# Stick-breaking attention: causal mask moved into the score matmul, second sigmoid kept in PSUM, PSUM banks assigned by name, splits moved to GpSimd

A Trainium2 kernel in Tile, reviewed for correctness before it was run.

## The reference

~~~python
import jax, jax.numpy as jnp
from jax import lax
import numpy as np
D_MODEL = 1024
BATCH = 1
SEQ = 1024
DEPTH = 2
CHUNK = 64
Q_BLOCK = 128
NORM_EPS = 1e-6
SB_HEADS = 8
SB_HEAD_DIM = 64
SB_WIDTH = SB_HEADS * SB_HEAD_DIM
POOL_WINDOWS = (2, 4, 8, 16)
POOL_GROUPS = len(POOL_WINDOWS)
POOL_WIDTH = D_MODEL - SB_WIDTH
POOL_GROUP_DIM = POOL_WIDTH // POOL_GROUPS
EVEN_IN_WIDTH = 3 * SB_WIDTH + POOL_WIDTH
EVEN_MIX_WIDTH = SB_WIDTH + POOL_WIDTH
GLA_HEADS = 4
GLA_KEY_WIDTH = D_MODEL // 2
GLA_VALUE_WIDTH = D_MODEL
GLA_KEY_DIM = GLA_KEY_WIDTH // GLA_HEADS
GLA_VALUE_DIM = GLA_VALUE_WIDTH // GLA_HEADS
GLA_GATE_RANK = 16
GLA_TAU = 16.0
ODD_IN_WIDTH = 2 * GLA_KEY_WIDTH + 2 * GLA_VALUE_WIDTH + GLA_GATE_RANK
FFN_HIDDEN = 2816
CONV_WIDTH = 3
N_EVEN = (DEPTH + 1) // 2
N_ODD = DEPTH // 2
kernel_name = "hybrid_stickbreak_pool_gla_convffn"
def rms_norm(x, gain):
    xf = x.astype(jnp.float32)
    y = xf * lax.rsqrt(jnp.mean(xf * xf, axis=-1, keepdims=True) + NORM_EPS)
    return (y * gain.astype(jnp.float32)).astype(x.dtype)
def stick_breaking_attention(q, k, v):
    b, s, h, dh = q.shape
    qh = jnp.transpose(q, (0, 2, 1, 3))
    kh = jnp.transpose(k, (0, 2, 1, 3))
    vh = jnp.transpose(v, (0, 2, 1, 3))
    scale = dh ** -0.5
    key_pos = jnp.arange(s)
    def block(i):
        start = i * Q_BLOCK
        q_blk = lax.dynamic_slice_in_dim(qh, start, Q_BLOCK, axis=2)
        z = jnp.einsum('bhqd,bhkd->bhqk', q_blk, kh,
                       preferred_element_type=jnp.float32) * scale
        q_pos = start + jnp.arange(Q_BLOCK)
        visible = key_pos[None, :] < q_pos[:, None]
        log_fail = jnp.where(visible, jax.nn.log_sigmoid(-z), 0.0)
        cum_rev = lax.cumsum(log_fail, axis=3, reverse=True)
        later = jnp.concatenate([cum_rev[..., 1:], jnp.zeros_like(cum_rev[..., :1])], axis=-1)
        weights = jnp.where(visible, jnp.exp(jax.nn.log_sigmoid(z) + later), 0.0)
        return jnp.einsum('bhqk,bhkd->bhqd', weights.astype(vh.dtype), vh)
    out = lax.map(block, jnp.arange(s // Q_BLOCK))
    return jnp.transpose(out, (1, 0, 3, 2, 4)).reshape(b, s, h * dh)
def multiscale_pool(xb, pool_w, pool_scale):
    b, s, _ = xb.shape
    groups = xb.reshape(b, s, POOL_GROUPS, POOL_GROUP_DIM)
    prefix = jnp.cumsum(groups.astype(jnp.float32), axis=1)
    prefix = jnp.pad(prefix, ((0, 0), (1, 0), (0, 0), (0, 0)))
    pos = jnp.arange(1, s + 1, dtype=jnp.float32)
    outs = []
    for g, w in enumerate(POOL_WINDOWS):
        pg = jnp.pad(prefix[:, :, g], ((0, 0), (w - 1, 0), (0, 0)))
        window_sum = pg[:, w:] - pg[:, :s]
        count = jnp.minimum(pos, float(w))[None, :, None]
        pooled = window_sum / count - groups[:, :, g].astype(jnp.float32)
        outs.append(jnp.einsum('bsc,cd->bsd', pooled.astype(xb.dtype), pool_w[g]))
    return jnp.concatenate(outs, axis=-1) * pool_scale
def gated_linear_attention(q, k, v, log_alpha):
    b, s, h, dk = q.shape
    dv = v.shape[-1]
    n = s // CHUNK
    def chunks(t):
        return jnp.moveaxis(t.reshape(b, n, CHUNK, h, t.shape[-1]), 1, 0)
    qc = chunks(q.astype(jnp.float32))
    kc = chunks(k.astype(jnp.float32))
    vc = chunks(v.astype(jnp.float32))
    cum = jnp.cumsum(chunks(log_alpha), axis=2)
    total = cum[:, :, -1]
    k_dec = kc * jnp.exp(total[:, :, None] - cum)
    chunk_decay = jnp.exp(total)
    def step(state, inp):
        q_c, k_c, v_c, decay_c = inp
        state = decay_c[..., None] * state + jnp.einsum('bchk,bchv->bhkv', k_c, v_c)
        return state, jnp.einsum('bchk,bhkv->bchv', q_c, state)
    state0 = jnp.zeros((b, h, dk, dv), jnp.float32)
    _, out = lax.scan(step, state0, (qc, k_dec, vc, chunk_decay))
    return jnp.moveaxis(out, 0, 1).reshape(b, s, h, dv)
def even_mixer(h, w_in, q_gain, k_gain, pool_w, pool_scale, w_out):
    b, s, _ = h.shape
    proj = h @ w_in
    q, k, v, xb = jnp.split(proj, [SB_WIDTH, 2 * SB_WIDTH, 3 * SB_WIDTH], axis=-1)
    q = rms_norm(q.reshape(b, s, SB_HEADS, SB_HEAD_DIM), q_gain)
    k = rms_norm(k.reshape(b, s, SB_HEADS, SB_HEAD_DIM), k_gain)
    v = v.reshape(b, s, SB_HEADS, SB_HEAD_DIM)
    o_a = stick_breaking_attention(q, k, v)
    o_b = multiscale_pool(xb, pool_w, pool_scale)
    return jnp.concatenate([o_a.astype(h.dtype), o_b.astype(h.dtype)], axis=-1) @ w_out
def odd_mixer(h, w_in, w_a2, b_a, o_gain, w_out):
    b, s, _ = h.shape
    proj = h @ w_in
    q, k, v, r, a_low = jnp.split(
        proj, [GLA_KEY_WIDTH, 2 * GLA_KEY_WIDTH, 2 * GLA_KEY_WIDTH + GLA_VALUE_WIDTH,
               2 * GLA_KEY_WIDTH + 2 * GLA_VALUE_WIDTH], axis=-1)
    q = q.reshape(b, s, GLA_HEADS, GLA_KEY_DIM) * (GLA_KEY_DIM ** -0.5)
    k = k.reshape(b, s, GLA_HEADS, GLA_KEY_DIM)
    v = v.reshape(b, s, GLA_HEADS, GLA_VALUE_DIM)
    gate_logit = (a_low @ w_a2 + b_a).astype(jnp.float32).reshape(b, s, GLA_HEADS, GLA_KEY_DIM)
    log_alpha = jax.nn.log_sigmoid(gate_logit) / GLA_TAU
    o = gated_linear_attention(q, k, v, log_alpha)
    o = rms_norm(o, o_gain).reshape(b, s, GLA_VALUE_WIDTH).astype(h.dtype)
    return (o * jax.nn.silu(r)) @ w_out
def conv_ffn(h, w_up, conv_w, conv_b, w_down):
    s = h.shape[1]
    u = h @ w_up
    up = jnp.pad(u, ((0, 0), (CONV_WIDTH - 1, 0), (0, 0)))
    conv = conv_b
    for j in range(CONV_WIDTH):
        conv = conv + conv_w[j] * up[:, j:j + s]
    a, g = jnp.split(conv, 2, axis=-1)
    return (jax.nn.silu(a) * g) @ w_down
def setup_inputs(seed: int = 0) -> dict:
    key = jax.random.key(seed)
    ks = jax.random.split(key, 20)
    f32 = jnp.float32
    def nrm(k, shape, scale):
        return jax.random.normal(k, shape, f32) * scale
    return {
        "x": nrm(ks[0], (BATCH, SEQ, D_MODEL), 1.0),
        "mix_norm_even": 1.0 + nrm(ks[1], (N_EVEN, D_MODEL), 0.02),
        "w_in_even": nrm(ks[2], (N_EVEN, D_MODEL, EVEN_IN_WIDTH), D_MODEL ** -0.5),
        "sb_q_gain": 1.0 + nrm(ks[3], (N_EVEN, SB_HEAD_DIM), 0.02),
        "sb_k_gain": 1.0 + nrm(ks[4], (N_EVEN, SB_HEAD_DIM), 0.02),
        "pool_w": nrm(ks[5], (N_EVEN, POOL_GROUPS, POOL_GROUP_DIM, POOL_GROUP_DIM), POOL_GROUP_DIM ** -0.5),
        "pool_scale": 1.0 + nrm(ks[6], (N_EVEN, POOL_WIDTH), 0.1),
        "w_out_even": nrm(ks[7], (N_EVEN, EVEN_MIX_WIDTH, D_MODEL), EVEN_MIX_WIDTH ** -0.5),
        "mix_norm_odd": 1.0 + nrm(ks[8], (N_ODD, D_MODEL), 0.02),
        "w_in_odd": nrm(ks[9], (N_ODD, D_MODEL, ODD_IN_WIDTH), D_MODEL ** -0.5),
        "gla_w_a2": nrm(ks[10], (N_ODD, GLA_GATE_RANK, GLA_KEY_WIDTH), GLA_GATE_RANK ** -0.5),
        "gla_b_a": nrm(ks[11], (N_ODD, GLA_KEY_WIDTH), 0.01),
        "gla_o_gain": 1.0 + nrm(ks[12], (N_ODD, GLA_VALUE_DIM), 0.02),
        "w_out_odd": nrm(ks[13], (N_ODD, GLA_VALUE_WIDTH, D_MODEL), GLA_VALUE_WIDTH ** -0.5),
        "ffn_norm": 1.0 + nrm(ks[14], (DEPTH, D_MODEL), 0.02),
        "ffn_w_up": nrm(ks[15], (DEPTH, D_MODEL, 2 * FFN_HIDDEN), D_MODEL ** -0.5),
        "ffn_conv_w": nrm(ks[16], (DEPTH, CONV_WIDTH, 2 * FFN_HIDDEN), CONV_WIDTH ** -0.5),
        "ffn_conv_b": nrm(ks[17], (DEPTH, 2 * FFN_HIDDEN), 0.01),
        "ffn_w_down": nrm(ks[18], (DEPTH, FFN_HIDDEN, D_MODEL), FFN_HIDDEN ** -0.5),
    }
def reference(x, mix_norm_even, w_in_even, sb_q_gain, sb_k_gain, pool_w, pool_scale, w_out_even,
              mix_norm_odd, w_in_odd, gla_w_a2, gla_b_a, gla_o_gain, w_out_odd,
              ffn_norm, ffn_w_up, ffn_conv_w, ffn_conv_b, ffn_w_down):
    for layer in range(DEPTH):
        if layer % 2 == 0:
            i = layer // 2
            x = x + even_mixer(rms_norm(x, mix_norm_even[i]), w_in_even[i], sb_q_gain[i],
                               sb_k_gain[i], pool_w[i], pool_scale[i], w_out_even[i])
        else:
            i = layer // 2
            x = x + odd_mixer(rms_norm(x, mix_norm_odd[i]), w_in_odd[i], gla_w_a2[i],
                              gla_b_a[i], gla_o_gain[i], w_out_odd[i])
        x = x + conv_ffn(rms_norm(x, ffn_norm[layer]), ffn_w_up[layer], ffn_conv_w[layer],
                         ffn_conv_b[layer], ffn_w_down[layer])
    return x
_drawn_inputs = setup_inputs
def setup_inputs(seed=0):
    import zlib
    import numpy as np
    out = dict(_drawn_inputs(seed))
    spreads = {}
    factors = {'mix_norm_even': 2.816,
     'sb_q_gain': 8.0,
     'sb_k_gain': 8.0,
     'mix_norm_odd': 3.473,
     'gla_b_a': 22.145,
     'gla_o_gain': 21.871,
     'ffn_norm': 2.878,
     'ffn_conv_b': 6.012}
    for name, (base, spread) in spreads.items():
        noise = np.random.default_rng([zlib.crc32(name.encode()), seed]).standard_normal(out[name].shape)
        drawn = base * np.exp(spread * noise) if base else spread * noise
        out[name] = __import__('jax').numpy.asarray(drawn.astype(out[name].dtype))
    for name, factor in factors.items():
        out[name] = (out[name] * factor).astype(out[name].dtype)
    return out
~~~

## The kernel before

This version passed the check below.

Parts that the change does not touch are left out, as marked.

~~~python
import itertools
from contextlib import ExitStack
import numpy as np
import concourse.bass as bass
import concourse.tile as tile
from concourse import mybir
from concourse.masks import make_identity
from concourse._compat import with_exitstack
F32 = mybir.dt.float32
R32 = mybir.dt.float32r
AF = mybir.ActivationFunctionType
ALU = mybir.AluOpType
P = 128
T = 1024
D = 1024
KT = D // P
NT = T // P
EPS = 1e-6
HEADS = 8
HD = 64
NPAIR = HEADS // 2
POOLG = 4
HALO = 16
GH = 4
GDK = 128
GDV = 256
RANK = 16
NCH = T // 64
TAU = 16.0
FH = 2816
FT = FH // P
FGROUP = 2
C_MIXE = 0
C_FFN0 = 8
C_MIXO = 16
C_FFN1 = 24
C_QG = 32
C_KG = 33
C_PS = 34
C_BA = 38
C_OG = 42
C_CONV = 44
NPAR = C_CONV + 2 * 4 * 2 * FT
@with_exitstack
def trunk_kernel(
    ctx: ExitStack,
    tc: tile.TileContext,
    xT: bass.AP,
# ... lines 49 to 64 left out
    wdn: bass.AP,
    yT: bass.AP,
):
    nc = tc.nc
    V, S, G, PE = nc.vector, nc.scalar, nc.gpsimd, nc.tensor
    PSUM = bass.MemoryType.PSUM
    ctx.enter_context(tc.manual_schedule(engines={mybir.EngineType.PE}))
    const = ctx.enter_context(tc.tile_pool(name="const", bufs=1))
    wpool = ctx.enter_context(tc.tile_pool(name="wpool", bufs=2))
    hpool = ctx.enter_context(tc.tile_pool(name="hpool", bufs=16))
    small = ctx.enter_context(tc.tile_pool(name="small", bufs=2))
    xpool = ctx.enter_context(tc.tile_pool(name="xpool", bufs=11))
    psum = ctx.enter_context(tc.tile_pool(name="psum", bufs=2, space=PSUM))
    dram = ctx.enter_context(tc.tile_pool(name="dram", bufs=1, space=bass.MemoryType.DRAM))
    def slot(dtype, name):
        return xpool.tile([P, T], dtype, tag="x", name=name)
    def bank(tag):
        return psum.tile([P, 512], F32, tag=tag, name=tag)
    HALVES = [slice(0, 512), slice(512, 1024)]
    ORDER = [0, 4, 1, 5, 2, 6, 3, 7]
    def load_split(src, pool=None, tags=("whi", "wlo", "wraw"), eng=None, nb=2, raw=None, parts=None):
        n = src.shape[1]
        pool = pool or wpool
        if raw is None:
            raw = (pool if len(tags) > 2 else wpool).tile([P, n], F32, tag=tags[2] if len(tags) > 2 else "wraw",
                                                      name="wraw", bufs=2 if "draw" in tags else 1)
        hi = pool.tile([P, n], R32, tag=tags[0], name="whi", bufs=nb)
        lo = pool.tile([P, n], R32, tag=tags[1], name="wlo", bufs=nb)
        def part(cs):
            nc.sync.dma_start(raw[:, cs], src[:, cs])
            S.copy(hi[:, cs], raw[:, cs])
            (eng or V).tensor_tensor(lo[:, cs], raw[:, cs], hi[:, cs].bitcast(F32), op=ALU.subtract)
        if parts is not None:
            parts.extend(lambda cs=cs: part(cs) for cs in HALVES)
        else:
            part(slice(0, n))
        return hi, lo
    def mm3(out, w, a, first, last):
        (wh, wl), (ah, al) = w, a
        n = len(out)
        for i in range(n):
            PE.matmul(out[i], wh, ah[i], start=first, stop=False)
        for i in range(n):
            PE.matmul(out[i], wh, al[i], start=False, stop=False)
        for i in range(n):
            PE.matmul(out[i], wl, ah[i], start=False, stop=last)
    def halves(t):
        return [t[:, cs] for cs in HALVES]
    def run(*gens):
        for g in gens:
            for _ in g:
                pass
    class Filler:
        def __init__(self):
            self.gens, self.debt = [], 0.0
        def add(self, *gens):
            self.gens += gens
        def fill(self, us):
            self.debt += us
            while self.gens and self.debt > 0:
                try:
                    c = next(self.gens[0])
                except StopIteration:
                    self.gens.pop(0)
                    continue
                if c is None:
                    return
                self.debt -= c
            if not self.gens:
                self.debt = 0.0
        def drain(self, others=()):
            others = list(others)
            for g in self.gens:
                for c in g:
                    while c is None and others:
                        try:
                            if next(others[0]) is not None:
                                break
                        except StopIteration:
                            others.pop(0)
            self.gens, self.debt = [], 0.0
    def linear(src, h, evac, tag, ks=None, eng=None, hook=None, late=None):
        w = load_split(src, eng=eng) if not isinstance(src, tuple) else src
        ks = ks or list(range(KT))
        ps = [bank(tag), bank(tag)]
        for n, k in enumerate(ks):
            if hook and n in hook:
# ... lines 152 to 155 left out
            yield 1.3
        if late is not None:
            late.append(lambda: [evac(cs, p) for cs, p in zip(HALVES, ps)])
            return
        for cs, p in zip(HALVES, ps):
            evac(cs, p)
    def linear_h(src, h, evac, ks=None, eng=None, tag="lin"):
        w = load_split(src, eng=eng)
        ks = ks or list(range(KT))
        for cs in HALVES:
            ps = bank(tag)
            for n, k in enumerate(ks):
                sl = slice(n * P, (n + 1) * P)
# ... lines 169 to 172 left out
    class Norm:
        def __init__(self, gain_col, acc_tile, sq_tile, add_eng=None):
            self.col, self.acc_tile, self.sq_tile = gain_col, acc_tile, sq_tile
            self.h, self.add_eng = [], add_eng
        def add(self, x, parts=None):
            k = len(self.h)
            hi = hpool.tile([P, T], R32, tag="h", name="h_hi")
            lo = hpool.tile([P, T], R32, tag="h", name="h_lo")
            g = pcol(self.col + k)
            for cs in parts or [slice(0, T)]:
                S.activation(hi[:, cs], x[:, cs], AF.Copy, scale=g)
                V.scalar_tensor_tensor(lo[:, cs], x[:, cs], g, hi[:, cs].bitcast(F32), op0=ALU.mult,
                                       op1=ALU.subtract)
            self.h.append((hi, lo))
            if k == 0:
                self.acc = self.acc_tile()
                S.activation(self.acc, x, AF.Square)
                return
            sq = self.sq_tile()
            S.activation(sq, x, AF.Square)
            (self.add_eng or (V if k == KT - 1 else G)).tensor_tensor(self.acc, self.acc, sq, op=ALU.add)
        def stats(self, tag):
            st = bank(tag)
            for j in range(NT):
                PE.matmul(st[:, 2 * j:2 * j + 2], self.acc[:, j * P:(j + 1) * P], ones[:, 0:2],
                          start=True, stop=True, skip_group_check=True)
            rt = small.tile([P, NT], F32, tag="rt", name="rt")
            S.activation(rt, st[:, 0:2 * NT].rearrange("p (j c) -> p j c", c=2)[:, :, 0],
                         AF.Sqrt, scale=1.0 / D, bias=epsc)
            V.reciprocal(rstd_tok, rt)
            self.dg = self.sq_tile()
            V.tensor_tensor(self.dg.rearrange("p (j m) -> p j m", m=P),
                            ident.unsqueeze(1).to_broadcast([P, NT, P]),
                            rstd_tok.unsqueeze(2).to_broadcast([P, NT, P]), op=ALU.mult)
        def spread(self, tags):
            for cs in HALVES:
                bc = bank(next(tags))
                PE.matmul(bc, ones, self.dg[:, cs], start=True, stop=True)
                S.copy(rstd_bc[:, cs], bc)
    class NormBlocks(Norm):
        def __init__(self, layer, gain_col, acc_tile, sq_tile):
# ... lines 214 to 216 left out
        def block(self, src, g=None):
            t = hpool.tile([P, T], R32, tag="h", name="blk")
            hi, lo = t[:, 0:512], t[:, 512:T]
            S.activation(hi, src, AF.Copy, scale=g)
            V.scalar_tensor_tensor(lo, src, g, hi.bitcast(F32), op0=ALU.mult, op1=ALU.subtract)
            return t
        def add(self, m, x):
            xs[m] = dram.tile([P, T], F32, tag=f"xs{self.layer}_{m}", name="xs")
            nc.sync.dma_start(xs[m], x)
            g = pcol(self.col + m)
            if m < KT // 2:
                self.b11.append(self.block(x[:, 0:512], g))
# ... lines 229 to 236 left out
            else:
                sq = self.sq_tile()
                S.activation(sq, x, AF.Square)
                (V if self.n == KT else G).tensor_tensor(self.acc, self.acc, sq, op=ALU.add)
            S.activation(x, x, AF.Copy, scale=g)
    prm = const.tile([P, NPAR], F32, name="prm")
    nc.sync.dma_start(prm[:, 0:C_CONV], par[:, 0:C_CONV])
    cntc = const.tile([P, 4, 16], F32, name="cntc")
    ident = const.tile([P, P], F32, name="ident")
    make_identity(nc, ident)
    ones = const.tile([P, P], F32, name="ones")
    G.memset(ones, 1.0)
    epsc = const.tile([P, 1], F32, name="epsc")
    G.memset(epsc, EPS)
    ind2 = const.tile([P, 2], F32, name="ind2")
    G.memset(ind2, 0.0)
    G.memset(ind2[0:64, 0:1], 1.0)
    G.memset(ind2[64:128, 1:2], 1.0)
    rstd_bc = const.tile([P, T], F32, name="rstd_bc")
    rstd_tok = const.tile([P, NT], F32, name="rstd_tok")
    def pcol(c):
        return prm[:, c:c + 1]
    ev = ExitStack()
    ep = ev.enter_context(tc.tile_pool(name="even", bufs=2, reuse_waits="tile"))
    def etile(tag, dtype=F32, n=T, bufs=2):
        return ep.tile([P, n], dtype, tag=tag, name=tag, bufs=bufs)
    norm = Norm(C_MIXE, lambda: slot(F32, "nacc"), lambda: etile("kl"), V)
    for k in range(KT):
        xt = slot(F32, "xt")
        if k == 0:
            pq, pk = [], []
            w_q0 = load_split(wqk[0], eng=G, parts=pq)
            w_k0 = load_split(wqk[NPAIR], eng=G, raw=etile("kg", F32, T, 1), parts=pk)
            for cs, p in zip(HALVES, (pq, pk)):
                nc.sync.dma_start(xt[:, cs], xT[0:P, cs])
                p[0]()
            pq[1]()
            pk[1]()
        else:
# ... lines 276 to 279 left out
    h = norm.h
    vt = [None] * NPAIR
    def values(half):
        wt = [load_split(wv[half, c], ep if half == 0 else None, ("ath", "atl") if half == 0 else ("whi", "wlo"))
              for c in range(2)]
        for pp in range(2):
            vt[2 * half + pp] = [slot(R32, "vt") for _ in range(2)]
        for j in range(NT):
            ps = bank("lin")[:, 0:256]
            for k in range(KT):
                wh, wl = wt[k // 4]
                sl = slice((k % 4) * 256, (k % 4 + 1) * 256)
                ts_ = slice(j * P, (j + 1) * P)
                mm_h, mm_l = h[k][0][:, ts_], h[k][1][:, ts_]
                PE.matmul(ps, mm_h, wh[:, sl], start=k == 0, stop=False)
                PE.matmul(ps, mm_h, wl[:, sl], start=False, stop=False)
                PE.matmul(ps, mm_l, wh[:, sl], start=False, stop=k == KT - 1)
                yield 0.325
            rs = rstd_tok[:, j:j + 1]
            for pp in range(2):
                dst = vt[2 * half + pp][j // 4].rearrange("p (j h t d) -> p j h t d", j=4, h=2, t=2)[:, j % 4]
                src = ps[:, pp * P:(pp + 1) * P].rearrange("p (h d) -> p h d", h=2)
                S.activation(dst[:, :, 0, :], src, AF.Copy, scale=rs)
                V.scalar_tensor_tensor(dst[:, :, 1, :], src, rs, dst[:, :, 0, :].bitcast(F32),
                                       op0=ALU.mult, op1=ALU.subtract)
    rows = [(slice(64 * a, 64 * a + 64), slice(64 - 64 * a, 128 - 64 * a)) for a in range(2)]
    preps = {}
    W1, W2, W3, W4, W5 = 5, 4, 3, 3, 4
    def qk_prep(p, start=None):
        qg = slot(F32, "qg")
        sc = small.tile([P, 2, NT, 2], F32, tag="sc", name="sc")
        sqs = {}
        def square(i, cs, ps):
            sqs[i, cs.start] = sq = etile("sq", F32, 512, 2)
            S.activation(sq, ps, AF.Square)
        def stats(i):
            st = bank("d")
            for j in range(NT):
                sq = sqs[i, 512 * (j // 4)]
                PE.matmul(st[:, 2 * j:2 * j + 2], sq[:, (j % 4) * P:(j % 4 + 1) * P], ind2,
                          start=True, stop=True, skip_group_check=True)
            rb = rstd_tok.unsqueeze(2).to_broadcast([P, NT, 2])
            V.tensor_tensor(sc[:, i], st[:, 0:16].rearrange("p (j c) -> p j c", c=2), rb, op=ALU.mult)
            V.tensor_tensor(sc[:, i], sc[:, i], rb, op=ALU.mult)
        def q_evac(cs, ps):
            S.activation(qg[:, cs], ps, AF.Copy, scale=pcol(C_QG))
            square(0, cs, ps)
        kg = etile("kg", F32, T, 1)
        def k_evac(cs, ps):
            S.activation(kg[:, cs], ps, AF.Copy, scale=pcol(C_KG))
            square(1, cs, ps)
        if start is not None:
            yield from start(q_evac, k_evac)
            stats(0)
            yield 1.7
            yield None
        else:
            yield from linear_h(wqk[p], h, q_evac, eng=G)
            for _ in range(W1):
                yield None
            stats(0)
            yield 1.7
            yield from linear_h(wqk[NPAIR + p], h, k_evac, eng=G)
            for _ in range(W2):
                yield None
        stats(1)
        yield 1.7
        sf = sc.rearrange("p a j c -> p (a j c)")
        S.activation(sf, sf, AF.Sqrt, scale=1.0 / HD, bias=epsc)
        V.reciprocal(sf, sf)
        V.tensor_tensor(sc, sc, rstd_tok.unsqueeze(1).unsqueeze(3).to_broadcast([P, 2, NT, 2]), op=ALU.mult)
        qsc = small.tile([P, 2, NT * 2], F32, tag="qsc", name="qsc", bufs=3)
        V.tensor_scalar_mul(qsc[:, 0], sf[:, 0:16], HD ** -0.5)
        V.tensor_scalar_mul(qsc[:, 1], sf[:, 0:16], -(HD ** -0.5))
        yield None
        yield None
        rks = []
        for i in range(2):
            rk = etile("sq", F32, 512, 2)
            V.tensor_copy(rk.rearrange("p (j h d) -> p j h d", j=4, h=2),
                          sc[:, 1, 4 * i:4 * i + 4].unsqueeze(3).to_broadcast([P, 4, 2, HD]))
            rks.append(rk)
        for _ in range(W3):
            yield None
        for i, cs in enumerate(HALVES):
            bc = bank("d")
            for j in range(4):
                PE.transpose(bc[:, j * P:(j + 1) * P], rks[i][:, j * P:(j + 1) * P], ident)
            V.tensor_tensor(kg[:, cs], kg[:, cs], bc, op=ALU.mult)
        yield 1.7
        preps[p] = qg, kg, qsc
        if p == 0:
            stack(p, 0)
        yield None
    heads = {}
    def stack(p, a):
        qg, kg, qsc = preps[p]
        qs, kh, kl = etile("qs", R32), etile("kh", R32), etile("kl", R32)
        r, o = rows[a]
        S.copy(kh[r], kg[r])
        S.copy(qs[r], qg[r])
        V.tensor_sub(kl[r], kg[r], kh[r].bitcast(F32))
        V.tensor_sub(qs[o], qg[r], qs[r].bitcast(F32))
        G.tensor_scalar(kh[o], kh[r].bitcast(F32), 1.0, 0.0, op0=ALU.mult, op1=ALU.add)
        G.tensor_scalar(kl[o], kl[r].bitcast(F32), 1.0, 0.0, op0=ALU.mult, op1=ALU.add)
        heads[p, a] = qs, kh, kl, qsc
    o_a = [None] * NPAIR
    o_b = [None] * POOLG
    o_d = {}
    SPILL = 2
    def pool_in(g):
        ob = o_b[g] = slot(F32, "o_b")
        yield from linear_h(wxb[g], h, lambda cs, ps: V.tensor_tensor(
            ob[:, cs], ps, rstd_bc[:, cs], op=ALU.mult), eng=G)
        w = 2 << g
        pooled = []
        for i in (1, 0):
            b0 = (512 - 16) * i
            n = 512 + 16 * i
            cur = ob[:, b0:b0 + n]
            for s in range(g + 1):
                d = 1 << s
                nx = etile("pw", F32, 528)
                if i == 0:
                    G.tensor_scalar(nx[:, 0:d], cur[:, 0:d], 1.0, 0.0, op0=ALU.mult, op1=ALU.add)
# ... lines 405 to 407 left out
                cur = nx
            if i == 0:
                G.tensor_tensor(cur[:, 0:16], cur[:, 0:16], cntc[:, g], op=ALU.mult)
            cs = HALVES[i]
            V.scalar_tensor_tensor(ob[:, cs], cur[:, n - 512:n], 1.0 / w, ob[:, cs],
                                   op0=ALU.mult, op1=ALU.subtract)
    def pool_out(g):
        ob = o_b[g]
        gh, gl = load_split(poolw[g], ep, ("gh", "gl"), nb=1)
        for cs in HALVES:
            ph, pl = etile("ph", R32, 512, 1), etile("pl", R32, 512, 1)
            S.copy(ph, ob[:, cs])
            V.tensor_sub(pl, ob[:, cs], ph.bitcast(F32))
            for _ in range(W4):
                yield None
            po = bank("lin")
            mm3([po], (gh, gl), ([ph], [pl]), True, True)
            S.activation(ob[:, cs], po, AF.Copy, scale=pcol(C_PS + g))
            yield 0.65
        if g < SPILL:
            o_d[g] = dram.tile([P, T], F32, tag=f"ob{g}", name="ob")
            nc.sync.dma_start(o_d[g], ob)
    mix = [None] * KT
    x = [None] * KT
    first, last = [4, 5, 6, 0, 1, 2], [7, 3]
    def split_h(k):
        if k - NPAIR in o_d:
            return load_split(o_d[k - NPAIR], hpool, ("h", "h"), nb=16)
        src = o_a[k] if k < NPAIR else o_b[k - NPAIR]
        mh = hpool.tile([P, T], R32, tag="h", name="mh")
        ml = hpool.tile([P, T], R32, tag="h", name="ml")
        S.copy(mh, src)
        V.tensor_sub(ml, src, mh.bitcast(F32))
        return mh, ml
    def out_first():
        for k in first:
            mix[k] = split_h(k)
            yield None
            yield None
        for m in range(KT):
            x[m] = slot(F32, "x")
            nc.sync.dma_start(x[m], xT[m * P:(m + 1) * P, :])
            def add_x(cs, ps, m=m):
                V.tensor_tensor(x[m][:, cs], x[m][:, cs], ps, op=ALU.add)
            if m == 2:
# ... lines 453 to 457 left out
    units = []
    for p in range(NPAIR):
        for a in range(2):
            for g in range(NT // 2):
                grp = {"at": {}, "left": 0, "p": p, "a": a, "g": g}
                for iq in range(2):
                    above = None
                    for c in range((2 * g + iq) // 4, -1, -1):
                        u = Unit()
                        u.p, u.a, u.g, u.iq, u.c, u.grp, u.above = p, a, g, iq, c, grp, above
                        u.i = 2 * g + iq
                        u.k0, u.k1 = 512 * c, min((u.i + 1) * P, 512 * c + 512)
                        u.n = u.k1 - u.k0
                        grp["left"] += 1
                        units.append(u)
                        above = u
    def scores(u):
        qs, kh, kl, qsc = heads[u.p, u.a]
        z = bank("z")[:, 0:u.n]
        lq = qs[:, u.i * P:(u.i + 1) * P]
        PE.matmul(z, lq, kh[:, u.k0:u.k1], start=True, stop=False)
        PE.matmul(z, lq, kl[:, u.k0:u.k1], start=False, stop=True)
        col = 2 * u.i + u.a
        n = u.n
        u.pt = pt = etile("pt", F32, 513, 3)
        S.activation(pt[:, 0:n], z, AF.Sigmoid, scale=qsc[:, 1, col:col + 1])
        u.bt = bt = etile("bt", F32, 512, 3)
        S.activation(bt[:, 0:n], z, AF.Sigmoid, scale=qsc[:, 0, col:col + 1])
        if u.above is None:
            G.memset(pt[:, n:n + 1], 1.0)
            for d_, fill in ((pt[:, n - P:n], 1.0), (bt[:, n - P:n], 0.0)):
                G.affine_select(out=d_, in_=d_, compare_op=ALU.is_gt, fill=fill,
                                base=0, pattern=[[-1, P]], channel_multiplier=1)
    def weights(u):
        pt, bt, n = u.pt, u.bt, u.n
        first_ = u.above is None
        if not first_:
            V.tensor_copy(pt[:, n:n + 1], u.above.pt[:, 0:1])
        pr = pt[:, 0:n][:, ::-1]
        V.tensor_tensor_scan(pr, pr, pr, 1.0 if first_ else u.above.pt[:, 0:1],
                             op0=ALU.mult, op1=ALU.bypass)
        V.tensor_tensor(bt[:, 0:n], bt[:, 0:n], pt[:, 1:n + 1], op=ALU.mult)
    def transpose(u):
        tp = bank("t")
        nb = u.n // P
        for jj in range(nb):
            PE.transpose(tp[:, jj * P:(jj + 1) * P], u.bt[:, jj * P:(jj + 1) * P], ident)
        at = u.grp["at"]
        if u.c not in at:
            at[u.c] = (ep.tile([P, 4, 256], R32, tag="ath", name="ath"),
                       ep.tile([P, 4, 256], R32, tag="atl", name="atl"))
        ah, al = at[u.c]
        qsl = slice(u.iq * P, u.iq * P + P)
        tv = tp[:, 0:u.n].rearrange("p (j q) -> p j q", q=P)
        S.copy(ah[:, 0:nb, qsl], tv)
        V.tensor_sub(al[:, 0:nb, qsl], tv, ah[:, 0:nb, qsl].bitcast(F32))
    def outputs(grp):
        p, a, g, at = grp["p"], grp["a"], grp["g"], grp["at"]
        po = bank("d")[:, 0:256]
        nj = 2 * g + 2
        for j in range(nj):
            vv = vt[p][j // 4].rearrange("p (j h d) -> p j h d", j=4, h=2)[:, j % 4, a]
            q0 = P if j == nj - 1 else 0
            ah, al = at[j // 4]
            PE.matmul(po[:, q0:], vv, ah[:, j % 4, q0:], start=j == 0, stop=False,
                      skip_group_check=True)
            PE.matmul(po[:, q0:], vv, al[:, j % 4, q0:], start=False, stop=j == nj - 1,
                      skip_group_check=True)
        vl = small.tile([P, 256], F32, tag="ov", name="ov", bufs=1)
        S.copy(vl[0:64], po[64:128])
        if o_a[p] is None:
            o_a[p] = slot(F32, "o_pair")
        V.tensor_add(o_a[p][64 * a:64 * a + 64, g * 256:(g + 1) * 256], po[0:64], vl[0:64])
    def start_qk(q_evac, k_evac):
        pss = [bank("lin"), bank("lin"), bank("t"), bank("t")]
        for k in range(KT):
            sl = slice(k * P, (k + 1) * P)
# ... lines 535 to 539 left out
            q_evac(cs, ps)
        for cs, ps in zip(HALVES, pss[2:4]):
            k_evac(cs, ps)
        yield None
    v0 = values(0)
    fl = Filler()
    fl.add(v0)
    for c in qk_prep(0, start_qk):
        if c is None:
            fl.fill(4.0)
    norm.spread(itertools.repeat("d"))
    fl.drain()
    seg = {
        (0, 0): [(qk_prep(1), 26.0)],
        (0, 1): [(pool_in(0), 10.4), (pool_in(1), 10.4)],
        (1, 0): [(qk_prep(2), 26.0), (pool_out(0), 1.3)],
        (1, 1): [(values(1), 20.7), (pool_out(1), 1.3)],
        (2, 0): [(qk_prep(3), 26.0)],
        (2, 1): [(pool_in(2), 10.4), (pool_in(3), 10.4)],
        (3, 0): [(pool_out(2), 1.3), (out_first(), 64.0)],
        (3, 1): [],
    }
    RATES = [0.915, 0.656, 0.822, 0.93, 0.975, 0.8, 0.743]
    F1, F2 = 0.442, 0.5
    FIX = 0
# ... lines 565 to 570 left out
    LAG = 2
    N = len(units)
    for s in range(-LAG, N):
        rate = 0.0
        if s + LAG < N:
            u = units[s + LAG]
            if (u.p, u.a) != cur:
# ... lines 578 to 582 left out
                if u.a == 0:
                    stack(u.p, 1)
                elif u.p + 1 < NPAIR:
                    stack(u.p + 1, 0)
                cur = (u.p, u.a)
            scores(u)
            rate = per_col * (u.n + FIX)
        fl.fill(rate * F1)
        if 0 <= s + 1 < N:
            weights(units[s + 1])
        done = pend
        if s >= 0:
            u = units[s]
            transpose(u)
            u.grp["left"] -= 1
            pend = u.grp if u.grp["left"] == 0 else None
        fl.fill(rate * F2)
        if done is not None:
            outputs(done)
        fl.fill(rate * (1 - F1 - F2))
    fl.drain()
    outputs(pend)
    mix[NPAIR - 1] = split_h(NPAIR - 1)
    xs = [None] * KT
    norm = NormBlocks(0, C_FFN0, lambda: slot(F32, "nacc"), lambda: slot(F32, "nsq"))
    ws = [load_split(wol[0]), load_split(wol[1], ep, ("qs", "kh"))]
    for m in ORDER:
        sl = slice(m * P, (m + 1) * P)
        for i, cs in enumerate(HALVES):
            ps = bank(("lin", "z")[i])
            for n, k in enumerate(last):
                mm3([ps], (ws[n][0][:, sl], ws[n][1][:, sl]), ([mix[k][0][:, cs]], [mix[k][1][:, cs]]),
                    n == 0, n == len(last) - 1)
            V.tensor_tensor(x[m][:, cs], x[m][:, cs], ps, op=ALU.add)
        norm.add(m, x[m])
    ev.close()
    def accumulate(ws, acts, tags, after=None, order=range(KT)):
        n = len(ws)
        for m in order:
            sl = slice(m * P, (m + 1) * P)
            pss = [bank(next(tags)), bank(next(tags))]
            for i, cs in enumerate(HALVES):
                for k in range(n):
                    mm3([pss[i]], (ws[k][0][:, sl], ws[k][1][:, sl]),
                        ([acts[k][0][:, cs]], [acts[k][1][:, cs]]), k == 0, k == n - 1)
                V.tensor_tensor(x[m][:, cs], x[m][:, cs], pss[i], op=ALU.add)
            if after is not None:
                after(m)
    def ffn(layer, nm, after, onward=None):
        ev = ExitStack()
        up = ev.enter_context(tc.tile_pool(name=f"up{layer}", bufs=1, reuse_waits="tile"))
        T0, T1 = HALVES
        def ut(name, n=T, dtype=R32):
            return up.tile([P, n], dtype, name=name, tag=name)
        def raw_a(i):
            raw = wpool.tile([P, T], F32, tag="wraw", name="wraw", bufs=1)
            nc.sync.dma_start(raw, wup[layer, i])
            hi = wpool.tile([P, T], R32, tag="whi", name="whi")
            lo = wpool.tile([P, T], R32, tag="wlo", name="wlo")
            S.copy(hi, raw)
            V.tensor_sub(lo, raw, hi.bitcast(F32))
            return raw, hi, lo
        raw_g, s12, s34 = (ut(n, T, F32) for n in ("raw_g", "s12", "s34"))
        s12h, s12l, s34h, s34l, a22 = (ut(n) for n in ("s12h", "s12l", "s34h", "s34l", "a22"))
# ... lines 647 to 650 left out
        def sum12(i):
            V.tensor_tensor(s12[:, T0], raw_g[:, T0], raw_g[:, T1], op=ALU.add)
            V.tensor_tensor(s12[:, T1], s12[:, T0], raws[i][:, T0], op=ALU.subtract)
        def sum34(i):
            V.tensor_tensor(s34[:, T0], raws[i][:, T0], raw_g[:, T0], op=ALU.subtract)
            V.tensor_tensor(s34[:, T1], raws[i][:, T1], s12[:, T1], op=ALU.subtract)
        def split(hi, lo, src):
            S.copy(hi, src)
            V.tensor_sub(lo, src, hi.bitcast(F32))
        def split_s12():
            split(s12h, s12l, s12)
        def split_s34():
            split(s34h, s34l, s34)
        def split_a22():
            split(a22[:, T0], a22[:, T1], raw_g[:, T1])
        tags = itertools.cycle(("lin", "z", "t", "d"))
        def prod(a, rt, ps, first=True):
            for k in range(4):
                sl = slice(k * P, (k + 1) * P)
                (wh, wl), (ah, al) = (a[0][:, sl], a[1][:, sl]), (rt[k][:, T0], rt[k][:, T1])
                for n, (w, m) in enumerate(((wh, ah), (wh, al), (wl, ah))):
                    PE.matmul(ps, w, m, start=first and k == 0 and n == 0, stop=k == 3 and n == 2,
                              skip_group_check=True)
        rhs = {n: [None] * 4 for n in ("T1", "T2", "T3", "T4")}
        def rblock(n, k):
            if n == "T4" and k < 3:
                t = slot(R32, "T4")
            elif n == "T1":
                t = hpool.tile([P, T], R32, tag="h", name="blk")
            else:
                t = ut(f"{n}_{k}")
            src = {"T1": x[k][:, T0], "T3": x[k][:, T1], "T2": x[k + 4][:, T1], "T4": x[k + 4][:, T0]}[n]
            split(t[:, T0], t[:, T1], src)
            rhs[n][k] = t
        def scaled(dst, cs):
            V.tensor_tensor(dst, dst, rstd_bc[:, cs], op=ALU.mult)
        class Pair:
            def __init__(self, i):
                self.i = i
                tmp, self.ua, self.ug = tm[i % 2], us[2 * i % 3], us[(2 * i + 1) % 3]
                self.p1, self.u2, self.u3 = tmp[:, T0], tmp[:, T1], tmp[:, T0]
                self.A, self.B, self.C, self.D = (bank(t) for t in ("lin", "z", "t", "d"))
            def P1(self):
                self.ah, self.al = A.pop(self.i)
                prod((self.ah, self.al), nm.b11, self.A)
                S.copy(self.p1, self.A)
            def P5(self):
                prod((s12h[:, T0], s12l[:, T0]), rhs["T1"], self.B)
            def P6(self):
                prod((s12h[:, T1], s12l[:, T1]), rhs["T2"], self.A, False)
                S.copy(self.u2, self.A)
            def P2(self):
                prod((self.ah[:, T1], self.al[:, T1]), nm.b21, self.C)
                V.tensor_tensor(self.ua[:, T0], self.p1, self.C, op=ALU.add)
            def P7(self):
                prod((s34h[:, T0], s34l[:, T0]), rhs["T3"], self.A, False)
                S.copy(self.u3, self.A)
                V.tensor_tensor(self.ug[:, T1], self.u3, self.B, op=ALU.add)
            def P4(self):
# ... lines 710 to 712 left out
            def P3(self):
                prod((s34h[:, T1], s34l[:, T1]), nm.b22, self.B, False)
                V.tensor_tensor(self.ua[:, T1], self.u2, self.B, op=ALU.add)
        def conv(m, u, c):
            b = C_CONV + (layer * 2 * FT + m) * 4
            S.activation(c, u, AF.Identity, scale=pcol(b + 2), bias=pcol(b + 3))
            V.scalar_tensor_tensor(c[:, 1:], u[:, :T - 1], pcol(b + 1), c[:, 1:],
                                   op0=ALU.mult, op1=ALU.add)
# ... lines 721 to 723 left out
        for i in (0, FT):
            _, hi, lo = raw_a(i)
            ps = [bank(next(tags)), bank(next(tags))]
            for n, k in enumerate(ORDER):
                rt = (nm.b11[k], nm.b12[k]) if k < 4 else (nm.b21[k - 4], nm.b22[k - 4])
# ... lines 729 to 731 left out
                if i and n == 3:
                    nm.stats(next(tags))
            pss.append(ps)
        nm.spread(tags)
# ... lines 736 to 740 left out
        for k in range(4):
            E = TENG(k)
            lo_, hi_ = x[k], x[k + 4]
            E.tensor_tensor(lo_[:, T0], lo_[:, T1], lo_[:, T0], op=ALU.subtract)
            E.tensor_tensor(lo_[:, T1], hi_[:, T1], lo_[:, T1], op=ALU.subtract)
            E.tensor_tensor(hi_[:, T1], hi_[:, T1], lo_[:, T0], op=ALU.subtract)
# ... lines 747 to 761 left out
        def first_down():
            for f, raw in ((0, s12), (1, s34)):
                w = load_split(wdn[layer, f])
                nc.sync.dma_start(raw, acts[f])
                t = [hpool.tile([P, T], R32, tag="h", name="act") for g in ("ahi", "alo")]
# ... lines 767 to 769 left out
        for i in range(FT):
# ... lines 771 to 808 left out
            act = dram.tile([P, T], F32, tag=f"act{layer}_{i}", name="act")
# ... lines 810 to 816 left out
        dn = ev.enter_context(tc.tile_pool(name=f"dn{layer}", bufs=2, reuse_waits="tile"))
        tags = itertools.cycle(("lin", "z", "t", "d"))
        f = 0
        for gi, n in enumerate(DGROUPS):
            last = gi == len(DGROUPS) - 1
            ws, hl = [], []
            for _ in range(n):
                if gi == 0:
                    w, t = down[f]
                else:
                    w = load_split(wdn[layer, f], dn, ("dhi", "dlo", "draw"), nb=6)
                    a32 = dn.tile([P, T], F32, tag="a32", name="a32")
                    nc.sync.dma_start(a32, acts[f])
                    if last:
                        t = [wpool.tile([P, T], R32, tag=g, name="act") for g in ("whi", "wlo")]
                    else:
                        t = [hpool.tile([P, T], R32, tag="h", name="act") for g in ("ahi", "alo")]
# ... lines 834 to 846 left out
    DGROUPS = [2, 3, 3, 3, 3, 3, 3, 2]
# ... lines 848 to 861 left out
    op = ev.enter_context(tc.tile_pool(name="odd", bufs=1, reuse_waits="tile"))
    h = norm.h
    def t32(name, shape=(P, T)):
        return op.tile(list(shape), F32, tag="t32", name=name, bufs=3)
    alow = op.tile([P, T], R32, name="alow")
    w2s = op.tile([P, GH * GDK], R32, name="w2s")
    gate, qhl, vhl, sr = {}, {}, {}, {}
    atok = small.tile([P, NT, RANK], F32, tag="atok", name="atok", bufs=1)
# ... lines 870 to 873 left out
    def q_proj(hd):
# ... lines 875 to 877 left out
        qh = op.tile([P, T], R32, tag="qh", name="qh")
        ql = op.tile([P, T], R32, tag="ql", name="ql")
# ... lines 880 to 888 left out
    def v_proj(hd):
        n = GDV + (RANK if hd == 0 else 0)
        wt = [load_split((wov0 if hd == 0 else wov[hd - 1])[c]) for c in range(2)]
        vh = [op.tile([P, 4, GDV], R32, tag="vm", name="vh", bufs=4) for _ in range(2)]
        vl = [op.tile([P, 4, GDV], R32, tag="vm", name="vl", bufs=4) for _ in range(2)]
# ... lines 894 to 929 left out
    def gates(hd):
# ... lines 931 to 941 left out
        dec = small.tile([P, NCH], F32, tag="dec", name="dec")
# ... lines 943 to 952 left out
    def keys(hd):
        k32, (e, _) = k32s[hd], gate[hd]
        V.tensor_tensor(k32, k32, e, op=ALU.mult)
        kdh = op.tile([P, NT, GDK], R32, tag="kdh", name="kdh")
        kdl = op.tile([P, NT, GDK], R32, tag="kdl", name="kdl")
# ... lines 958 to 967 left out
    def recur(hd, kd, fl, us):
# ... lines 969 to 971 left out
        ss = small.tile([P, NT], F32, tag="ss", name="ss")
        st_prev = None
        todo = None
        def read(j, sh, sl_):
# ... lines 976 to 984 left out
            jk = small.tile([P, GDV], F32, tag="ov", name="junk", bufs=1)
            S.activation(jk, oj, AF.Square, accum_out=ss[:, j:j + 1])
        for j in range(NT):
            sh = op.tile([P, 2, GDV], R32, tag="sh", name="sh", bufs=2)
            sl_ = op.tile([P, 2, GDV], R32, tag="sl", name="sl", bufs=2)
            for half in range(2):
# ... lines 991 to 997 left out
                st = op.tile([P, GDV], F32, tag="state", name="state", bufs=2)
# ... lines 999 to 1013 left out
    def gated(hd, oraw, ss):
# ... lines 1015 to 1020 left out
        for f in range(2):
            mh = op.tile([P, T], R32, tag="vm", name="mh", bufs=4)
            ml = op.tile([P, T], R32, tag="vm", name="ml", bufs=4)
# ... lines 1024 to 1093 left out
def kernel(**inputs):
# ... lines 1095 to 1101 left out
    par = np.concatenate(
        [
            _cols(a["mix_norm_even"][0]), _cols(a["ffn_norm"][0]),
            _cols(a["mix_norm_odd"][0]), _cols(a["ffn_norm"][1]),
            np.tile(a["sb_q_gain"][0], 2)[:, None], np.tile(a["sb_k_gain"][0], 2)[:, None],
# ... lines 1107 to 1128 left out
    args = [nc.dram_tensor(k, v.shape, _mybir.dt.from_np(v.dtype), kind="ExternalInput").ap()
            for k, v in arrays.items()]
    out = nc.dram_tensor("out_yT", (D, T), _mybir.dt.from_np(np.dtype("float32")), kind="ExternalOutput").ap()
# ... lines 1132 to 1136 left out
~~~

## The change

The change takes work off VectorE and the SBUF scratch in the attention loop. The causal mask becomes a third matmul that adds -1e30 above and on the diagonal, so the two `affine_select` passes go away. The stick probability stays in its PSUM bank through an in-place sigmoid. PSUM is handed out bank by bank so that the loop can give three banks to scores and one to outputs, and several hi/lo subtractions and the boundary-column copy move to GpSimd.

~~~diff
--- before.py
+++ after.py
@@ -15,8 +15,9 @@
 D = 1024
 KT = D // P
 NT = T // P
 EPS = 1e-6
+MASK = 1e30
 HEADS = 8
 HD = 64
 NPAIR = HEADS // 2
 POOLG = 4
@@ -73,14 +74,19 @@
     wpool = ctx.enter_context(tc.tile_pool(name="wpool", bufs=2))
     hpool = ctx.enter_context(tc.tile_pool(name="hpool", bufs=16))
     small = ctx.enter_context(tc.tile_pool(name="small", bufs=2))
     xpool = ctx.enter_context(tc.tile_pool(name="xpool", bufs=11))
-    psum = ctx.enter_context(tc.tile_pool(name="psum", bufs=2, space=PSUM))
+    psum = ctx.enter_context(tc.tile_pool(name="psum", bufs=1, space=PSUM))
     dram = ctx.enter_context(tc.tile_pool(name="dram", bufs=1, space=bass.MemoryType.DRAM))
     def slot(dtype, name):
         return xpool.tile([P, T], dtype, tag="x", name=name)
+    turns = {}
+    def share_out(**uses):
+        turns.clear()
+        turns.update({u: itertools.cycle(b) for u, b in uses.items()})
     def bank(tag):
-        return psum.tile([P, 512], F32, tag=tag, name=tag)
+        return psum.tile([P, 512], F32, tag=f"bank{next(turns[tag])}", name=tag)
+    share_out(lin=(0, 1), z=(2, 3), t=(4, 5), d=(6, 7))
     HALVES = [slice(0, 512), slice(512, 1024)]
     ORDER = [0, 4, 1, 5, 2, 6, 3, 7]
     def load_split(src, pool=None, tags=("whi", "wlo", "wraw"), eng=None, nb=2, raw=None, parts=None):
         n = src.shape[1]
@@ -253,14 +259,21 @@
     G.memset(ind2[0:64, 0:1], 1.0)
     G.memset(ind2[64:128, 1:2], 1.0)
     rstd_bc = const.tile([P, T], F32, name="rstd_bc")
     rstd_tok = const.tile([P, NT], F32, name="rstd_tok")
+    nbig = const.tile([P, P], R32, name="nbig")
+    later = const.tile([P, P], R32, name="later")
     def pcol(c):
         return prm[:, c:c + 1]
     ev = ExitStack()
     ep = ev.enter_context(tc.tile_pool(name="even", bufs=2, reuse_waits="tile"))
     def etile(tag, dtype=F32, n=T, bufs=2):
         return ep.tile([P, n], dtype, tag=tag, name=tag, bufs=bufs)
+    tri = etile("pw", F32, 528)[:, 0:P]
+    G.affine_select(out=tri, in_=ones, compare_op=ALU.is_ge, fill=0.0,
+                    base=0, pattern=[[1, P]], channel_multiplier=-1)
+    S.copy(later, tri)
+    S.activation(nbig, ident, AF.Copy, scale=-MASK)
     norm = Norm(C_MIXE, lambda: slot(F32, "nacc"), lambda: etile("kl"), V)
     for k in range(KT):
         xt = slot(F32, "xt")
         if k == 0:
@@ -312,9 +325,9 @@
         def square(i, cs, ps):
             sqs[i, cs.start] = sq = etile("sq", F32, 512, 2)
             S.activation(sq, ps, AF.Square)
         def stats(i):
-            st = bank("d")
+            st = bank("lin" if start is None else "d")
             for j in range(NT):
                 sq = sqs[i, 512 * (j // 4)]
                 PE.matmul(st[:, 2 * j:2 * j + 2], sq[:, (j % 4) * P:(j % 4 + 1) * P], ind2,
                           start=True, stop=True, skip_group_check=True)
@@ -361,9 +374,9 @@
             rks.append(rk)
         for _ in range(W3):
             yield None
         for i, cs in enumerate(HALVES):
-            bc = bank("d")
+            bc = bank("lin" if start is None else "d")
             for j in range(4):
                 PE.transpose(bc[:, j * P:(j + 1) * P], rks[i][:, j * P:(j + 1) * P], ident)
             V.tensor_tensor(kg[:, cs], kg[:, cs], bc, op=ALU.mult)
         yield 1.7
@@ -377,10 +390,10 @@
         qs, kh, kl = etile("qs", R32), etile("kh", R32), etile("kl", R32)
         r, o = rows[a]
         S.copy(kh[r], kg[r])
         S.copy(qs[r], qg[r])
-        V.tensor_sub(kl[r], kg[r], kh[r].bitcast(F32))
-        V.tensor_sub(qs[o], qg[r], qs[r].bitcast(F32))
+        G.tensor_tensor(kl[r], kg[r], kh[r].bitcast(F32), op=ALU.subtract)
+        G.tensor_tensor(qs[o], qg[r], qs[r].bitcast(F32), op=ALU.subtract)
         G.tensor_scalar(kh[o], kh[r].bitcast(F32), 1.0, 0.0, op0=ALU.mult, op1=ALU.add)
         G.tensor_scalar(kl[o], kl[r].bitcast(F32), 1.0, 0.0, op0=ALU.mult, op1=ALU.add)
         heads[p, a] = qs, kh, kl, qsc
     o_a = [None] * NPAIR
@@ -416,9 +429,9 @@
         gh, gl = load_split(poolw[g], ep, ("gh", "gl"), nb=1)
         for cs in HALVES:
             ph, pl = etile("ph", R32, 512, 1), etile("pl", R32, 512, 1)
             S.copy(ph, ob[:, cs])
-            V.tensor_sub(pl, ob[:, cs], ph.bitcast(F32))
+            G.tensor_tensor(pl, ob[:, cs], ph.bitcast(F32), op=ALU.subtract)
             for _ in range(W4):
                 yield None
             po = bank("lin")
             mm3([po], (gh, gl), ([ph], [pl]), True, True)
@@ -431,14 +444,14 @@
     x = [None] * KT
     first, last = [4, 5, 6, 0, 1, 2], [7, 3]
     def split_h(k):
         if k - NPAIR in o_d:
-            return load_split(o_d[k - NPAIR], hpool, ("h", "h"), nb=16)
+            return load_split(o_d[k - NPAIR], hpool, ("h", "h"), nb=16, eng=G)
         src = o_a[k] if k < NPAIR else o_b[k - NPAIR]
         mh = hpool.tile([P, T], R32, tag="h", name="mh")
         ml = hpool.tile([P, T], R32, tag="h", name="ml")
         S.copy(mh, src)
-        V.tensor_sub(ml, src, mh.bitcast(F32))
+        (V if k == NPAIR - 1 else G).tensor_tensor(ml, src, mh.bitcast(F32), op=ALU.subtract)
         return mh, ml
     def out_first():
         for k in first:
             mix[k] = split_h(k)
@@ -472,32 +485,30 @@
                         units.append(u)
                         above = u
     def scores(u):
         qs, kh, kl, qsc = heads[u.p, u.a]
-        z = bank("z")[:, 0:u.n]
+        n, first_ = u.n, u.above is None
+        u.z = z = bank("z")[:, 0:n]
         lq = qs[:, u.i * P:(u.i + 1) * P]
         PE.matmul(z, lq, kh[:, u.k0:u.k1], start=True, stop=False)
-        PE.matmul(z, lq, kl[:, u.k0:u.k1], start=False, stop=True)
+        PE.matmul(z, lq, kl[:, u.k0:u.k1], start=False, stop=not first_)
+        if first_:
+            PE.matmul(z[:, n - P:n], nbig, later, start=False, stop=True)
         col = 2 * u.i + u.a
-        n = u.n
         u.pt = pt = etile("pt", F32, 513, 3)
         S.activation(pt[:, 0:n], z, AF.Sigmoid, scale=qsc[:, 1, col:col + 1])
-        u.bt = bt = etile("bt", F32, 512, 3)
-        S.activation(bt[:, 0:n], z, AF.Sigmoid, scale=qsc[:, 0, col:col + 1])
+        S.activation(z, z, AF.Sigmoid, scale=qsc[:, 0, col:col + 1])
+    def weights(u):
+        n, pt, z = u.n, u.pt, u.z
         if u.above is None:
             G.memset(pt[:, n:n + 1], 1.0)
-            for d_, fill in ((pt[:, n - P:n], 1.0), (bt[:, n - P:n], 0.0)):
-                G.affine_select(out=d_, in_=d_, compare_op=ALU.is_gt, fill=fill,
-                                base=0, pattern=[[-1, P]], channel_multiplier=1)
-    def weights(u):
-        pt, bt, n = u.pt, u.bt, u.n
-        first_ = u.above is None
-        if not first_:
-            V.tensor_copy(pt[:, n:n + 1], u.above.pt[:, 0:1])
+        else:
+            G.tensor_scalar(pt[:, n:n + 1], u.above.pt[:, 0:1], 1.0, 0.0, op0=ALU.mult, op1=ALU.add)
         pr = pt[:, 0:n][:, ::-1]
-        V.tensor_tensor_scan(pr, pr, pr, 1.0 if first_ else u.above.pt[:, 0:1],
+        V.tensor_tensor_scan(pr, pr, z[:, ::-1], 1.0 if u.above is None else u.above.pt[:, 0:1],
                              op0=ALU.mult, op1=ALU.bypass)
-        V.tensor_tensor(bt[:, 0:n], bt[:, 0:n], pt[:, 1:n + 1], op=ALU.mult)
+        u.bt = etile("bt", F32, 512, 2)
+        V.tensor_tensor(u.bt[:, 0:n], z, pt[:, 1:n + 1], op=ALU.mult)
     def transpose(u):
         tp = bank("t")
         nb = u.n // P
         for jj in range(nb):
@@ -548,8 +559,9 @@
         if c is None:
             fl.fill(4.0)
     norm.spread(itertools.repeat("d"))
     fl.drain()
+    share_out(lin=(0, 1), z=(2, 3, 6), t=(4, 5), d=(7,))
     seg = {
         (0, 0): [(qk_prep(1), 26.0)],
         (0, 1): [(pool_in(0), 10.4), (pool_in(1), 10.4)],
         (1, 0): [(qk_prep(2), 26.0), (pool_out(0), 1.3)],
@@ -601,8 +613,9 @@
             outputs(done)
         fl.fill(rate * (1 - F1 - F2))
     fl.drain()
     outputs(pend)
+    share_out(lin=(0, 1), z=(2, 3), t=(4, 5), d=(6, 7))
     mix[NPAIR - 1] = split_h(NPAIR - 1)
     xs = [None] * KT
     norm = NormBlocks(0, C_FFN0, lambda: slot(F32, "nacc"), lambda: slot(F32, "nsq"))
     ws = [load_split(wol[0]), load_split(wol[1], ep, ("qs", "kh"))]
~~~

## The check

The check is the build for the chip, then a run in the instruction-level simulator with its race detector on. The run must end, and the outputs must be finite and agree with the reference within bounds. The ways it can end:

A. it passes
B. a data race: two accesses to the same memory (SBUF, PSUM or DRAM) that nothing orders, a PSUM bank conflict among them
C. a semaphore race: a wait that different increments can meet, or an increment or clear that is not ordered with a wait and can change what the wait sees
D. deadlock or hang: instructions wait on each other for ever, whether the build finds the cycle, the simulator stops, or the run times out
E. NaN or inf turns up in an output or on the way
F. wrong values: finite, but they differ from the reference by more than the check allows
G. a read of memory that was never written or still holds another tile's data, or an access out of bounds
H. the build refuses the kernel: no space, an operand or instruction that the hardware rules do not allow, or a check of the builder such as low-precision accumulation
I. the chip stops the program with an error

## The review, before the run

**Mask algebra.** `tri` keeps 1 where `m - p >= 0`, so `later[k, m] = 1` for m >= k. `nbig` is -1e30 times the identity. The product adds -1e30 at key m >= query p inside the last 128 columns, which start at key `i*P`. That is the exact complement of `key_pos < q_pos`. Unmasked entries receive only zeros. The scaled argument stays far below fp32 overflow, so `pt` saturates to 1 and `z` to 0, as the old fills did. With gains of 8 the old sigmoids already saw arguments near ±100, so saturation is not new. Safe.

**Score banks.** `z` now lives from `scores(s+2)` to `weights` of the same unit, one trip later. At `scores(s+2)` the live tiles are s+1 and s+2. With `z=(2, 3, 6)` the reused bank belonged to unit s-1, whose `weights` ran at trip s-2. No cycle with PE's program order.

**pt and bt.** `pt` has 3 slots. Unit u+1 takes the slot of u-2, last read in `weights(u-1)`. `u.above` is always the preceding unit, so its column 0 is still alive. `bt` drops to 2 slots. `weights(s+1)` precedes `transpose(s)`, so bt(s) and bt(s+1) are live, and bt(s+1) waits only for `transpose(s-1)`. Safe.

**Output bank.** `d=(7,)` serves only `outputs`, which takes one bank, finishes it and has S and V read it. `stats` and the `rk` transposes use "lin" when `start is None`. Preparation 0 uses "d" before the second `share_out`, while it still has banks 6 and 7.

**Strict rotation.** A two-slot tag could take whichever slot was free; a cycle always takes tile n-2's bank. Most likely that deadlocks only if a partly accumulated group is held while the same use is taken twice elsewhere. In the attention loop only the filler uses "lin", and its generators run one after another. In `ffn`, `nm.stats` and `nm.spread` land on the other bank of each pair from `pss`. Elided layer-1 code could still mix a long and a short holder; this is a small risk. After its first call in setup, `share_out` is called only after `fl.drain()`, and the last time after `outputs(pend)` as well.

**PSUM operands.** `S.activation(z, z, ...)` is an fp32 write by ScalarE, which is legal. The scan and the product each read one PSUM tensor and one SBUF tensor, within the limit of one PSUM tensor input stated in the Trainium skill (PSUM — Partial Sum Buffer). `op1=ALU.bypass` ignores the second scan stream, so replacing `pr` by `z[:, ::-1]` does not change values.

**GpSimd moves.** All new operands are in SBUF. R32 outputs from `G.tensor_tensor` already existed through `load_split(..., eng=G)`. Shifted partitions existed in `G.tensor_scalar(kh[o], kh[r]...)`. The new GpSimd-to-GpSimd dependency through `kl[r]` is tracked like the pool chain's.

**Space.** PSUM is 8 tags × 1 bank. The visible even-phase tiles use about 206.5 KiB of 208 before the change. Dropping one `bt` slot saves 2 KiB and the two constants add 1 KiB, so that phase shrinks. The extra 1 KiB persists. The visible `up` tiles total 68 KiB on about 138 KiB of shared pools, which still fits. The odd pool is partly hidden.

**Least trusted.** `PE.matmul(z[:, n - P:n], nbig, later, start=False, stop=True)` closes a group opened on `z[:, 0:n]`. For i%4 = 1, 2, 3 the width n is 256, 384 or 512, so only a sub-range gets the stop. `outputs` has the same shape and passes `skip_group_check=True`; this call does not. The hardware accumulates correctly, because the bits are set over all n columns. A checker tracking groups by bank accepts it; one tracking them by region might refuse it. `Norm.stats` passes the flag for closed groups too, which suggests habit rather than need.

Chances: A 0.63, B 0.04, C 0.01, D 0.08, E 0.02, F 0.05, G 0.05, H 0.10, I 0.02.

Forecast: A

## The result

The version deadlocked.

~~~text
DeadlockException: Deadlock detected!
Tile qs_1461 (needed by I-1465, InstTensorCopy from kernel.py::393) is waiting for a slot of tag 'qs' (without tag= or offset=, a tile's tag is its name) of pool 'even' (bufs=2); all of that tag's slots are held by qs_1077, qs_634.
Tile wraw_1735 (needed by I-1738, InstDMACopy from kernel.py::100) is waiting for a slot of tag 'wraw' (without tag= or offset=, a tile's tag is its name) of pool 'wpool' (bufs=1); all of that tag's slots are held by wraw_1480.
Tile lin_1062 (needed by I-1063, InstMatmult from kernel.py::380) is waiting for a slot of tag 'bank1' of pool 'psum' (bufs=1); all of that tag's slots are held by lin_1019.
Tile whi_1481 (needed by I-1484, InstTensorCopy from kernel.py::101) is waiting for a slot of tag 'whi' (without tag= or offset=, a tile's tag is its name) of pool 'wpool' (bufs=2); all of that tag's slots are held by whi_1014, whi_1256.
If the tiles on a line above must be live at the same time, raise bufs= for their tag or give some of them another tag.
  line 1145, in kernel: with _tile.TileContext(nc, schedule_with_timeline_sim=True) as tc:
~~~

## The repair

A later version passed the same check. Against the failing version:

~~~diff
--- before.py
+++ after.py
@@ -320,19 +320,19 @@
     W1, W2, W3, W4, W5 = 5, 4, 3, 3, 4
     def qk_prep(p, start=None):
         qg = slot(F32, "qg")
         sc = small.tile([P, 2, NT, 2], F32, tag="sc", name="sc")
         sqs = {}
         def square(i, cs, ps):
             sqs[i, cs.start] = sq = etile("sq", F32, 512, 2)
             S.activation(sq, ps, AF.Square)
         def stats(i):
-            st = bank("lin" if start is None else "d")
+            st = bank("t" if start is None else "d")
             for j in range(NT):
                 sq = sqs[i, 512 * (j // 4)]
                 PE.matmul(st[:, 2 * j:2 * j + 2], sq[:, (j % 4) * P:(j % 4 + 1) * P], ind2,
                           start=True, stop=True, skip_group_check=True)
             rb = rstd_tok.unsqueeze(2).to_broadcast([P, NT, 2])
             V.tensor_tensor(sc[:, i], st[:, 0:16].rearrange("p (j c) -> p j c", c=2), rb, op=ALU.mult)
             V.tensor_tensor(sc[:, i], sc[:, i], rb, op=ALU.mult)
         def q_evac(cs, ps):
             S.activation(qg[:, cs], ps, AF.Copy, scale=pcol(C_QG))
@@ -369,19 +369,19 @@
         rks = []
         for i in range(2):
             rk = etile("sq", F32, 512, 2)
             V.tensor_copy(rk.rearrange("p (j h d) -> p j h d", j=4, h=2),
                           sc[:, 1, 4 * i:4 * i + 4].unsqueeze(3).to_broadcast([P, 4, 2, HD]))
             rks.append(rk)
         for _ in range(W3):
             yield None
         for i, cs in enumerate(HALVES):
-            bc = bank("lin" if start is None else "d")
+            bc = bank("t" if start is None else "d")
             for j in range(4):
                 PE.transpose(bc[:, j * P:(j + 1) * P], rks[i][:, j * P:(j + 1) * P], ident)
             V.tensor_tensor(kg[:, cs], kg[:, cs], bc, op=ALU.mult)
         yield 1.7
         preps[p] = qg, kg, qsc
         if p == 0:
             stack(p, 0)
         yield None
     heads = {}
~~~

## Which parts matter

Each of these was run through the same check:

- only the part of the repair at lines 329 to 329 (from `st = bank("lin" if start is None else "d")`) of the failing version: deadlocked, as before
- only the part of the repair at lines 378 to 378 (from `bc = bank("lin" if start is None else "d")`) of the failing version: passed the check

## Why

The failing lines are `bc = bank("lin" if start is None else "d")` and the fixed rotation `tag=f"bank{next(turns[tag])}"`. They meet `Filler.drain`. When a generator being drained yields `None` and `others` is not empty, `drain` runs `next(others[0])`, so a later generator can start in the middle of an earlier one.

**Rotation.** The second `share_out` restarts "lin" at bank 0. `qk_prep(1)` takes banks 0 and 1 (q halves), 0 (`stats(0)`), then 1 and 0 (k halves). If `pool_in(0)` starts during the W2 waits, its `linear_h` opens its first half on bank 1. `stats(1)` then takes bank 0, and the first `bc` takes bank 1 again.

**Instruction numbers.** They fit this exactly, taking three matmuls per `linear_h` step.
- `whi_1014` implies a `load_split` over 1013–1018, so `lin_1019` is the bank opened right after it.
- Two steps (1020–1025) come before `stats(1)` (1026–1036).
- The scale code is 1037–1042, two more steps 1043–1048, the `rk` copies 1049–1052 and three more steps 1053–1061.
- `lin_1062` is the first `bc`, and line 380 is its `PE.transpose`.
- That `bc` block ends at 1067, the second is 1068–1073, and the eighth step is 1074–1076. `qs_1077` follows, as `stack(1, 0)`.

**The cycle.** In code order the holder `lin_1019` comes first and the waiter `lin_1062` second. The holder's last three matmuls (1074–1076) and its evacuation come after the waiter's transposes. PE is under `manual_schedule`, so it keeps code order. I-1063 waits for bank 1; bank 1 is freed only after matmuls that PE reaches after I-1063.

**The other lines of the message follow.** `whi_1014` is held by those unfinished matmuls. `whi_1256` fits the next load in code, also unread. `whi_1481` therefore waits, which keeps `wraw_1480` unread and blocks `wraw_1735`. `qs_1461` fits `stack(1, 1)`: its two predecessors are read by score matmuls stuck behind I-1063. Its `qs` copy at line 393 reads the finished `qg`, while the `kh` copy above it needs `kg`, which is still waiting on `bc`.

**The repair.** Changing only the `bc` line to "t" passed, so that line is the cure. With it, `stats(1)` takes the "lin" bank that `pool_in(0)` does not hold. The next "lin" user in this pair is `pool_in(0)`'s own second half, after its first half is evacuated.

"t" is safe because `transpose`, `stats` and the `bc` block each issue all their PE work without a yield. In the attention-loop code shown, no "t" bank stays half written across other code; `start_qk` fills two "t" banks over its whole loop, but that ends before the loop begins.

Changing only the `stats` line still deadlocked. By the same count the k halves then take 0 and 1, the open pool half takes 0, and the two `bc` tiles take 1 and 0. The second meets the held bank. That line was not needed for the pass.

**What is not settled.** The call that passes `others` at a segment change is left out, as are lines 169–172 of `linear_h`; the numbering supports both but does not print them. Keeping `bc` on "lin" with a two-slot tag that gives any free slot should also avoid this cycle, because `stats(1)` and both `bc` tiles could reuse the free slot in turn (not run). The mask matmul, the in-place sigmoid and the GpSimd moves play no part.

## On a chip

The build refuses the kernel, so this version does not reach a chip. If the same order and bank wait were emitted, PE would wait for a release that only its own later matmuls allow, which is the unsatisfiable wait that the Trainium skill (Debugging Trainium Hangs) lists as a cause of hangs. This rests on that page and on the code's PE order, not on a chip run.

## The review in hindsight

The review stated the condition that was met here: the rotation "deadlocks only if a partly accumulated group is held while the same use is taken twice elsewhere." It then closed the question with "In the attention loop only the filler uses "lin", and its generators run one after another." That step was assumed, and `Filler.drain` in the printed code contradicts it whenever `others` is passed: `while c is None and others:` followed by `next(others[0])` interleaves two generators.

`qk_prep` yields `None` W2 times before `stats(1)`, twice after the scale code and W3 times before `bc`. Each can advance the next generator by one step, and `pool_in` keeps its bank open over those yields.

The review noted that `stats` and the `rk` transposes had moved to "lin", but it did not write out the bank sequence of one preparation with a foreign group opened at each yield. Opening it after the k halves gives 1, then 0, then 1 again, which is the deadlock. The call that passes `others` is left out, so the certainty was not available, but the parameter and its loop were. D was given 0.08, while the least-trusted place was spent on a missing `skip_group_check`.

## What to carry to other kernels

When PSUM banks change from any free slot to a fixed rotation, write out the bank number of every use in code order, including code that a scheduler helper interleaves at a yield. On an engine kept in program order, a group left open across a yield blocks its bank for any use that the code places before the group's last matmuls, even while the other bank is free. Check whether short uses that finish their PE work without yielding share a rotation with such an open group; here, moving the `rk` transposes from "lin" to "t" alone passed the check.
